# A change to a kernel

A Trainium2 kernel in raw Bass. Each change is traced through the code before it is run; then its result is given, and at the end why.

## The inputs

From the reference program:

~~~python
D_MODEL = 1024
BATCH = 1
SEQ = 256
DEPTH = 1
GRID_W = 64
CTX_LEN = 256
N_MIXERS = 4
N_MOD = 6
EPS = 1e-6
FFN_HIDDEN = -(-8 * D_MODEL // (3 * 256)) * 256
GLA_HEADS = 4
GLA_QK = D_MODEL // 2
GLA_VD = D_MODEL
GLA_DK = GLA_QK // GLA_HEADS
GLA_DV = GLA_VD // GLA_HEADS
GLA_RANK = 16
GLA_GATE_NORM = 16.0
GLA_CHUNK = 64
GLA_IN = 2 * GLA_QK + GLA_VD + D_MODEL + 2 * GLA_RANK
HY_SHORT = 3
HY_BANDS = 16
HY_EMB = 1 + 2 * HY_BANDS
HY_FILTER_DIM = 64
HY_DECAY_TARGET = 1e-2
HY_FAST_DECAY = 0.3
HY_SLOW_DECAY = 1.5
ML_HEADS = 4
ML_INNER = 2 * D_MODEL
ML_DH = ML_INNER // ML_HEADS
ML_BLOCK = 4
ML_NBLOCKS = ML_INNER // ML_BLOCK
ML_CONV = 3
ML_CHUNK = 64
S5_GROUP = 16
S5_GROUPS = D_MODEL // S5_GROUP
S5_STATE = 64
S5_DT_MIN = 1e-3
S5_DT_MAX = 1e-1
N_GLA = (DEPTH + 3) // N_MIXERS
N_HY = (DEPTH + 2) // N_MIXERS
N_ML = (DEPTH + 1) // N_MIXERS
N_S5 = DEPTH // N_MIXERS
CHUNK = 64
A_HEADS = 8
A_DK = 128
A_DV = 128
A_CONV = 4
A_W = A_HEADS * A_DV
B_HEADS = 16
def setup_inputs(seed=0):
    out = dict(first_inputs(seed))
    for name, value in second_inputs(seed + 1).items():
        if name != "x":
            out[name + "_2"] = value
    return out
def setup_inputs(seed=0):
    import zlib
    import numpy as np
    out = dict(_drawn_inputs(seed))
    spreads = {}
    factors = {'gla_norm_g': 5.529,
     'b_ada_2': 3.086,
     'b_gate_2': 8.0,
     'a_log_2': 5.908,
     'norm_a_2': 8.0,
     'rel_bias_2': 5.005,
     'ln1_b_2': 2.781,
     'b_conv_ffn_2': 7.932,
     'ln2_b_2': 2.849}
    for name, (base, spread) in spreads.items():
        noise = np.random.default_rng([zlib.crc32(name.encode()), seed]).standard_normal(out[name].shape)
        drawn = base * np.exp(spread * noise) if base else spread * noise
        out[name] = jnp.asarray(drawn.astype(out[name].dtype))
    for name, factor in factors.items():
        out[name] = (out[name] * factor).astype(out[name].dtype)
    return out
~~~

## The kernel

This version passes the check below. Parts that the changes do not touch are left out, as marked.

~~~python
from contextlib import ExitStack
import concourse.bass as bass
from concourse import mybir
import numpy as np
F32 = mybir.dt.float32
F32R = mybir.dt.float32r
I32 = mybir.dt.int32
ALU = mybir.AluOpType
ACT = mybir.ActivationFunctionType
AX_X = mybir.AxisListType.X
P = 128
D = 1024
KT = D // P
T = 256
# ... lines 15 to 20 left out
DH, DDK = 8, 128
BH, BDH = 16, 64
# ... lines 23 to 26 left out
RAW, PARTS, TURNS = 6, 4, 4
LAYERS = [("mod_first", "R", 8), ("gla_k", "SAA", 2), ("gla_v", "SAA", 4), ("gla_q", "S", 2),
          ("gla_r", "S", 4), ("gla_out", "SA", 4), ("ffn_in", "SA", 22),
          ("ffn_out", "SA", 2), ("ffn_out_rest", "S", 9), ("qkv", "S", 12), ("z", "S", 4),
          ("band_q", "S", 4), ("band_k", "S", 4), ("band_v", "S", 4), ("gates", "S", 8),
          ("branch_a", "S", 4), ("branch_b", "S", 4), ("mix", "S", 4), ("up", "S", 22),
          ("down", "S", 11)]
def plan_stream():
    stream, first, count_of = [], {}, {"S": 0, "R": 0, "A": 0}
    turn = 0
    for layer, pattern, count in LAYERS:
        first[layer] = (count_of["S"], turn)
        for _ in range(count):
            for kind in pattern:
# ... lines 41 to 47 stand in the diff
           ("ln2_g_2", 8), ("ln2_b_2", 8), ("conv_ffn_2", 132), ("b_conv_ffn_2", 44)]
COL, NCOL = {}, 0
for _name, _n in COLUMNS:
# ... lines 51 to 53 left out
N_SPLIT = sum(count * pattern.count("S") for _, pattern, count in LAYERS)
# ... lines 55 to 72 left out
    [("solve_copied", 9)],
]
FILL = {"q_sums": 4, "k_sums": 8, "gates_spread": 12, "betas_spread": 14, ("products", 0): 16, (0, 0): 20, (0, 5): 21,
# ... lines 76 to 81 stand in the diff
    with ExitStack() as ctx:
        def sb(name, shape, dt=F32, scope=ctx):
            return scope.enter_context(nc.sbuf_tensor(name, shape, dt))
        signals = {}
        def S(name):
            if name not in signals:
                signals[name] = ctx.enter_context(nc.semaphore(name))
            return signals[name]
        PB = ctx.enter_context(nc.psum_tensor("panel_banks", [P, TURNS, 512], F32))
# ... lines 91 to 119 left out
        def col(name, i=0, n=1):
            return cols[:, COL[name] + i:COL[name] + i + n]
        with ExitStack() as scope:
            hhi = sb("act_hi", [P, 16, T], F32R, scope)
            hlo = sb("act_lo", [P, 16, T], F32R, scope)
# ... lines 125 to 145 left out
        with ExitStack() as scope:
# ... lines 147 to 151 left out
            g_x = take(8, 2 * T)
# ... lines 153 to 156 left out
            g_e3 = take(8, 2 * T)
# ... lines 158 to 183 left out
        with ExitStack() as scope:
# ... lines 185 to 200 left out
            h3 = take(KT, T, at_=m_at + 10240)
# ... lines 202 to 208 left out
            od = take(DH, T, at_=m_at + 4096)
# ... lines 210 to 215 left out
            ga = take(16, T, at_=m_at + 14336)
            ya = take(KT, T, at_=m_at + 18432)
            yb = take(KT, T, at_=m_at + 20480)
            ob = take(KT, T, at_=m_at + 22528)
        block = ctx.enter_context(nc.Block())
        @block.sync
        def _(sp):
# ... lines 223 to 233 left out
        def _(pool):
            made = [0]
            def step(ins):
# ... lines 237 to 281 left out
        def _(pe):
            split = [0]
            turn = [0]
# ... lines 285 to 289 left out
            def take_turn():
                t = turn[0]
                turn[0] += 1
                if t >= TURNS:
                    pe.wait_ge(S("panel_evacuated"), t - TURNS + 1)
                return t % TURNS
# ... lines 296 to 301 left out
            def quarter(j, h, m, b, x_unit, nf=1, ready=None):
# ... lines 303 to 310 left out
                if m:
                    ins.then_inc(S("multiplied"), 1)
            def panel(j, x_unit, nf=1, ready=None):
                b = [take_turn() for _ in range(nf)]
                for h in range(2):
                    open_half(j, h)
                    for m in range(2):
                        quarter(j, h, m, b, x_unit, nf, ready)
# ... lines 319 to 326 left out
            def token_panel(j, x_unit, tiles):
                b = [take_turn() for _ in range(len(tiles) // 2)]
                for h in range(2):
# ... lines 330 to 332 left out
                    ins.then_inc(S("multiplied"), 1)
# ... lines 334 to 371 left out
            pair = lambda k: 2 * k
# ... lines 373 to 377 left out
            for i in range(8):
                if i >= 3:
                    pe.wait_ge(S("gate_biased"), i - 2)
# ... lines 381 to 390 left out
            pe.wait_ge(S("gate_biased"), 8)
# ... lines 392 to 409 left out
            pe.wait_ge(S("panel_evacuated"), 18)
# ... lines 411 to 449 left out
            def norm_part(name, count, r, src, bank=0, signal="norm_sum"):
                pe.wait_ge(S(name), count + r + 1)
# ... lines 452 to 456 left out
            single = lambda k: k
# ... lines 458 to 471 left out
            for i in range(22):
                panel(j, single, ready=None if i else "h2_lo")
# ... lines 474 to 486 stand in the diff
                                             start=(f == 0 and m % 2 == 0), stop=(f == FT - 1))
                        ins.then_inc(S("multiplied"), 1)
                    j += 1
                return j
            j = project_hidden(j, first["ffn_out"][1], "hidden_lo")
# ... lines 492 to 494 left out
            for i in range(12):
                panel(j, single, ready=None if i else "h3_lo")
# ... lines 497 to 516 left out
            def fill(step):
                while filled[0] < FILL.get(step, 0):
                    q = filled[0]
                    if q % 4 == 0:
# ... lines 521 to 527 stand in the diff
                        if q % 2:
                            ins.then_inc(S("multiplied"), 1)
                    filled[0] += 1
            for i in range(4):
                if i == 3:
                    qk_norm(0)
                panel(j, single)
                j += 1
            fill("q_sums")
# ... lines 537 to 562 left out
            for t in range(2):
# ... lines 564 to 574 left out
                for p, (name, lhs, rhs) in enumerate(steps):
                    for sem, count in SOLVE_WAITS[p]:
                        pe.wait_ge(S(sem), count + t * SOLVE_COUNTS[sem])
                    bank = 2 * (p % 2)
# ... lines 579 to 631 left out
                    ins.then_inc(S("state_step"), 1)
            j += 12
            pe.wait_ge(S("delta_squares"), 4)
# ... lines 635 to 640 stand in the diff
                r = slice(BDH * (h % 2), BDH * (h % 2) + BDH)
                if h >= 2:
                    pe.wait_ge(S("band_shifted"), 2 * (h - 1))
                pe.matmul(MB[:, h % 2, 0:P], bq[r, h // 2, 0:P], bk[r, h // 2, 0:P], start=True, stop=True)
                pe.matmul(MB[:, h % 2, P:384], bq[r, h // 2, P:T], bk[r, h // 2, :], start=True, stop=True)\
                    .then_inc(S("band_scores"), 1)
            def band_values(h):
                pe.wait_ge(S("band_probs"), h + 1)
                if h >= 2:
                    pe.wait_ge(S("probs_turned"), h - 1)
                for n in range(3):
# ... lines 652 to 661 stand in the diff
                          skip_group_check=True).then_inc(S("band_out"), 1)
            band_scores(0)
            band_scores(1)
            for h in range(BH):
                band_values(h)
# ... lines 667 to 677 stand in the diff
                panel(j, upper)
                j += 1
            pe.wait_ge(S("ob_lo"), 1)
            for _ in range(4):
                panel(j, single)
                j += 1
            for i in range(4):
                panel(j, upper, ready=None if i else "merged_lo")
# ... lines 686 to 701 left out
        def _(act):
            def exp_table():
                act.preload_act_table_set("natural_log_exp_and_others")
# ... lines 705 to 713 left out
            def then(ins):
                steps[0] += 1
                ins.then_inc(S("act_step"), 1)
                act.wait_ge(S("act_step"), steps[0])
            def upper_half(v):
                while done[0] <= min(v, 2 * N_SPLIT - 1):
# ... lines 720 to 722 left out
                    if v_ >= PARTS:
                        act.wait_ge(S("multiplied"), v_ - PARTS + 1)
# ... lines 725 to 727 left out
            def upper_parts(j):
                upper_half(2 * j + 1)
            def product(j):
                upper_half(2 * j + 4)
                act.wait_ge(S("multiplied"), 2 * j + 2)
            def factor(out_, sums, n, which, name):
                then(act.activation(out_, sums, ACT.Ln, scale=1.0 / n, bias=eps[:, which:which + 1]))
                act.activation(out_, out_, ACT.Exp, scale=-0.5).then_inc(S(name), 1)
# ... lines 736 to 740 left out
            exp_table()
# ... lines 742 to 746 left out
            for a in range(N_ROWS):
                if a == TURNS:
                    act.wait_ge(S("norm_sum"), 1)
# ... lines 750 to 755 stand in the diff
                    .then_inc(S("h1_hi"), 1)
            for k in range(KT):
                for s in range(2):
                    act.wait_ge(S("h1_scaled"), 2 * k + s + 1)
                    o = h1[:, k, s * T:s * T + T]
                    ins = act.activation(o, o, ACT.Identity, bias=modc[:, k, s:s + 1])
# ... lines 762 to 768 left out
            for i in range(2):
                product(j)
                for m in range(2):
                    act.activation(g_k[:, 2 * i + m, :], PB[:, (2 * j + m) % TURNS, :], ACT.Copy)\
                        .then_inc(S("panel_evacuated"), 1)
                upper_parts(j + 2)
                j += 1
            for i in range(4):
                product(j)
                for m in range(2):
                    act.activation(g_v[:, 2 * m:2 * m + 2, i * GDV:i * GDV + GDV],
                                   PB[:, (2 * j + m) % TURNS, :].rearrange("p (a b) -> p a b", a=2), ACT.Copy)\
# ... lines 781 to 793 stand in the diff
                nonlocal turn
                turn += 1
                return PB[:, (turn - 1) % TURNS, :]
            def pair(b):
                return b.rearrange("p (a b) -> p a b", a=2)
            for i in range(2):
                product(j)
                act.activation(g_q[:, 2 * i:2 * i + 2, :], pair(bank()), ACT.Copy).then_inc(S("panel_evacuated"), 1)
                upper_parts(j + 2)
                j += 1
            act.wait_ge(S("cumulated"), 1)
            act.activation(g_e1, g_x[:, :, 0:T], ACT.Exp, scale=1 / 16).then_inc(S("gate_exp"), 1)
            act.activation(g_e2, g_x[:, :, 0:T], ACT.Exp, scale=-1 / 16).then_inc(S("gate_exp"), 1)
            upper_parts(j + 2)
            act.wait_ge(S("end_diff"), 1)
            act.activation(g_e3, g_e3, ACT.Exp, scale=1 / 16).then_inc(S("gate_exp"), 1)
            for i in range(4):
                product(j)
                act.activation(g_r[:, 2 * i:2 * i + 2, :], pair(bank()), ACT.Silu).then_inc(S("panel_evacuated"), 1)
# ... lines 813 to 815 left out
            for n in range(8):
                t, half = (2, 3, 0, 1)[n // 2], n % 2
                act.wait_ge(S("keys_transposed"), n + 1)
                act.activation(g_kt[:, t, half * 4:half * 4 + 4, :].rearrange("p a b -> p (a b)"),
                               MB[:, n % 4, :], ACT.Copy).then_inc(S("keys_turned"), 1)
# ... lines 821 to 828 left out
            def upper_tiles(name, src, done_name, base=0, ready=0, bias=None):
                for k in range(KT):
# ... lines 831 to 833 left out
                    else:
                        ins = act.activation(hhi[:, base + k, :], src(k), ACT.Identity, bias=bias(k))
                    ins.then_inc(S(done_name), 1)
            upper_tiles("gla_gated", lambda k: g_o[:, k // 2, k % 2, :], "gla_hi")
            def evacuate_scaled(b, r, scale):
                act.activation(sq2[:, 2 * r:2 * r + 2, :], pair(b), ACT.Square).then_inc(S("squares"), 1)
                for m in range(2):
                    f = 2 * r + m
                    ins = act.activation(y1[:, f, :], b[:, m * T:m * T + T], ACT.Identity, scale=scale[:, f:f + 1])
# ... lines 843 to 851 stand in the diff
            act.wait_ge(S("accumulated"), 32)
            act.dma_start(cwide[:], bass.AP(c_rows.tensor, D, [[0, P], [1, D]])).then_inc(S("c_landed"), 16)
            act.wait_ge(S("norm_sum"), 2)
            factor(rs[:, 0:T], MB[:, 0, 0:T], D, 0, "norm_factor")
            for r in range(4):
# ... lines 857 to 862 stand in the diff
            widen_c(2)
            def hidden_upper(i, name):
                act.wait_ge(S(name), i + 1)
                act.activation(fhi[:, i, :], f_g[:, i % 2, :], ACT.Copy).then_inc(S("panel_evacuated"), 1)
            for i in range(22):
                product(j)
                act.activation(f_s[:, i % 2, :], bank()[:, 0:T], ACT.Silu).then_inc(S("hidden_silu"), 1)
                upper_parts(j + 2)
# ... lines 871 to 878 left out
            act.wait_ge(S("multiplied"), 2 * j)
            banks = [bank() for _ in range(4)]
            for r in range(4):
                act.activation(sq2[:, 2 * r:2 * r + 2, :], pair(banks[r]), ACT.Square).then_inc(S("squares"), 1)
            act.wait_ge(S("gains_ready"), 2)
            for r in range(4):
                for m in range(2):
                    f = 2 * r + m
                    ins = act.activation(y1[:, f, :], banks[r][:, m * T:m * T + T], ACT.Identity,
                                         scale=gcol[:, f:f + 1])
                ins.then_inc(S("panel_evacuated"), 1)
# ... lines 890 to 893 left out
            act.activation(hm[:, 0, :], MB[0:DH, 0, 0:T], ACT.Sigmoid).then_inc(S("rows_act"), 1)
# ... lines 895 to 899 left out
            act.activation(hrow[:, 0:1], hrow[:, 0:1], ACT.Exp).then_inc(S("rows_act"), 1)
            act.wait_ge(S("rows_ready"), 2)
            act.activation(hm[:, 3, :], hm[:, 5, :], ACT.Exp).then_inc(S("rows_act"), 1)
            for i in range(12):
                product(j)
                b = bank()
                for m in range(2):
                    ins = act.activation(cy[:, i % 2, m, :], b[:, m * T:m * T + T], ACT.Identity,
                                         scale=col("conv_a_2", 72 + 2 * i + m))
# ... lines 909 to 911 left out
                act.activation(qkv[:, 2 * i:2 * i + 2, :], cy[:, i % 2, :, :], ACT.Silu)\
                    .then_inc(S("panel_evacuated"), 1)
                j += 1
            for i in range(4):
                product(j)
                act.activation(zs[:, 2 * i:2 * i + 2, :], pair(bank()), ACT.Silu).then_inc(S("panel_evacuated"), 1)
                upper_parts(j + 2)
                if i < 2:
                    act.wait_ge(S("panel_evacuated"), first["z"][1])
# ... lines 921 to 939 stand in the diff
            factor(rs2, all_banks, 1, 0, "qk_factor")
            tend("q_sums")
# ... lines 942 to 944 left out
            tend("k_sums")
            act.wait_ge(S("rows_spread"), 1)
            act.activation(flat(eg), all_banks, ACT.Exp).then_inc(S("eg_ready"), 1)
            act.wait_ge(S("decay_diff"), 1)
            act.activation(dm, dm, ACT.Exp).then_inc(S("decay_exp"), 1)
# ... lines 950 to 961 left out
            for c in range(NCH):
                rows = slice(CHUNK * (c % 2), CHUNK * (c % 2) + CHUNK)
                cs = slice(c * CHUNK, c * CHUNK + CHUNK)
                tend(("begun", c))
                tend(("predicted", c))
                act.wait_ge(S("corrected"), c + 1)
                act.activation(vn[rows, :], flat(MB[rows, 2:4, :]), ACT.Copy).then_inc(S("v_new"), 1)
                tend(("corrected", c))
                act.wait_ge(S("delta_out"), c + 1)
# ... lines 971 to 979 stand in the diff
            src = bass.AP(rel_bias.tensor, 0, [[1, 64], [REL, BH], [1, T - 64]])
            act.dma_start(bx[0:64, :, 64:T], src).then_inc(S("bias_landed"), 16)
            def band_exp(h):
                act.wait_ge(S("band_negmax"), h + 1)
                for n, (a, b) in enumerate(((0, P), (P, 384))):
                    act.activation(bp[:, h % 2, a:b], bp[:, h % 2, a:b], ACT.Exp, bias=bst[:, h % 2, 2 + n:3 + n],
                                   accum_out=bst[:, h % 2, 4 + n:5 + n]).then_inc(S("band_exp"), 1)
            band_exp(0)
            for h in range(BH):
                if h + 1 < BH:
                    band_exp(h + 1)
                act.wait_ge(S("probs_transposed"), h + 1)
# ... lines 992 to 1011 stand in the diff
                act.wait_ge(S("merged"), i + 1)
                act.activation(hhi[:, 8 + 2 * i:10 + 2 * i, :], ya[:, 2 * i:2 * i + 2, :], ACT.Copy)\
                    .then_inc(S("merged_hi"), 1)
            for dst in (ya, yb):
                for i in range(4):
# ... lines 1017 to 1026 stand in the diff
                for m in range(2):
                    f = 2 * i + m
                    ins = act.activation(y3[:, f, :], b[:, m * T:m * T + T], ACT.Identity,
                                         scale=mod2[:, 16 + f:17 + f])
                ins.then_inc(S("panel_evacuated"), 1)
                upper_parts(j + 2)
                j += 1
            def layer_norm(count, name, dst, done_name):
                act.wait_ge(S("ln_sum"), count)
                act.activation(rs[:, 0:T], MB[:, 0, 0:T], ACT.Copy, scale=1.0 / D).then_inc(S("ln_mean"), 1)
                for r in range(4):
                    act.wait_ge(S("ln_centred"), 4 * count + r - 3)
                    act.activation(sq2[:, 2 * r:2 * r + 2, :], y3[:, 2 * r:2 * r + 2, :], ACT.Square)\
                        .then_inc(S("ln_squares"), 1)
                act.wait_ge(S("ln_var"), count)
                factor(rs[:, T:2 * T], MB[:, 1, 0:T], D, 1, "ln_factor")
                for k in range(KT):
                    act.wait_ge(S("ln_scaled"), 8 * (count - 1) + k + 1)
# ... lines 1045 to 1048 left out
            def h4_upper(k):
                act.wait_ge(S("h4_ready"), k + 1)
                act.activation(hhi[:, k, :], h2[:, k, :], ACT.Copy).then_inc(S("h4_hi"), 1)
# ... lines 1052 to 1054 left out
            for i in range(22):
                product(j)
                b = bank()
                for m in range(2):
                    ins = act.activation(f_u[:, i % 2, m, :], b[:, m * T:m * T + T], ACT.Identity,
                                         scale=col("conv_ffn_2", 88 + 22 * m + i),
                                         bias=col("b_conv_ffn_2", 22 * m + i))
# ... lines 1062 to 1073 left out
            act.wait_ge(S("multiplied"), 2 * j)
            for r in range(4):
                b = bank()
                for m in range(2):
                    f = 2 * r + m
                    ins = act.activation(y3[:, f, :], b[:, m * T:m * T + T], ACT.Identity,
                                         scale=mod2[:, 40 + f:41 + f])
                ins.then_inc(S("panel_evacuated"), 1)
            layer_norm(2, "ln2_b_2", f_out, "out_ready")
        @block.vector
        def _(dve):
            done = [0]
            steps = [0]
            def then(ins):
                steps[0] += 1
                ins.then_inc(S("dve_step"), 1)
                dve.wait_ge(S("dve_step"), steps[0])
            def lower_half(v):
                while done[0] <= min(v, 2 * N_SPLIT - 1):
                    v_, (j, h) = done[0], divmod(done[0], 2)
                    u = 2 * place[("S", j)] + h
                    dve.wait_ge(S("upper_ready"), v_ + 1)
                    dve.tensor_tensor(wlo[:, v_ % PARTS, :], raw[:, u % RAW, :],
                                      whi[:, v_ % PARTS, :].bitcast(F32), ALU.subtract)\
                        .then_inc(S("parts_ready"), 1)
                    done[0] += 1
            def lower_parts(j):
                lower_half(2 * j + 1)
            def flat(v):
                return v.rearrange("p a b -> p (a b)")
            def lower(dst, full, upper, name):
                dve.tensor_tensor(dst, full, upper.bitcast(F32), ALU.subtract).then_inc(S(name), 1)
# ... lines 1106 to 1110 left out
            def accumulate(count=1):
                for _ in range(count):
# ... lines 1113 to 1116 left out
                    for h in range(2):
                        u = 2 * place[("A", n)] + h
                        dst = modc[:, 16 + 2 * n + h, 0:1] if n < 16 else mod2[:, 2 * n - 32 + h:2 * n - 31 + h]
                        dve.wait_ge(S(f"landed{u % RAW}"), 16 * (u // RAW + 1))
                        dve.tensor_tensor_reduce(raw[:, u % RAW, :], raw[:, u % RAW, :], cwide[:], 1.0, 0.0,
                                                 ALU.mult, ALU.add, dst).then_inc(S("accumulated"), 1)
# ... lines 1123 to 1128 stand in the diff
            for s in range(2):
                ins = dve.scalar_tensor_tensor(sc_a[:, s, :], modc[:, 8:16, s], 1.0, col("norm_g", 0, 8),
                                               ALU.add, ALU.mult)
            then(ins)
            dve.wait_ge(S("norm_factor"), 1)
            def h1_lower(k):
                dve.wait_ge(S("h1_hi"), k + 1)
                lower(flat(hlo[:, 2 * k:2 * k + 2, :]), h1[:, k, :], flat(hhi[:, 2 * k:2 * k + 2, :]), "h1_lo")
            for k in range(KT):
                for s in range(2):
                    dve.scalar_tensor_tensor(h1[:, k, s * T:s * T + T], (xt[:], xc)[s][:, k, :],
                                             sc_a[:, s, k:k + 1], rs[:, s * T:s * T + T], ALU.mult, ALU.mult)\
                        .then_inc(S("h1_scaled"), 1)
                if k >= 2:
# ... lines 1143 to 1149 stand in the diff
            lower_parts(1)
            for i in range(8):
                dve.wait_ge(S("gate_sum"), i + 1)
                dve.tensor_scalar(g_x[:, i, :], MB[:, i % 3, :], col("gla_b_gate", i), None, ALU.add)\
                    .then_inc(S("gate_biased"), 1)
            for j in range(2, 7):
                accumulate(2)
                lower_parts(j)
            for i in range(8):
                if i % 4 == 0:
                    dve.wait_ge(S("gate_soft"), i // 4 + 1)
                    x4, e4 = g_x[:, i:i + 4, :], g_e3[:, i:i + 4, :]
# ... lines 1162 to 1181 left out
            dve.wait_ge(S("panel_evacuated"), first["gla_r"][1])
# ... lines 1183 to 1220 left out
            for h in range(GH):
                dve.wait_ge(S("gla_squares"), h + 1)
                for v in range(2):
                    ins = dve.scalar_tensor_tensor(g_o[:, h, v, :], PB[:, h, v * T:v * T + T],
                                                   col("gla_norm_g", v), g_r[:, 2 * h + v, :], ALU.mult, ALU.mult)
                ins.then_inc(S("gla_read"), 1)
# ... lines 1227 to 1232 stand in the diff
                hi, lo = hhi[:, base + k, :].bitcast(F32), hlo[:, base + k, :]
                if bias is None:
                    ins = dve.tensor_tensor(lo, src, hi, ALU.subtract)
                else:
                    ins = dve.scalar_tensor_tensor(lo, src, bias, hi, ALU.add, ALU.subtract)
                ins.then_inc(S(name + "_lo"), 1)
            def staggered(make, split, behind=2, n=KT):
                for k in range(n + behind):
                    if k < n:
                        make(k)
                    if k >= behind:
                        split(k - behind)
            g_ot = lambda k: g_o[:, k // 2, k % 2, :]
            staggered(lambda k: dve.tensor_tensor(g_ot(k), g_ot(k), g_rs[:, k // 2, :], ALU.mult)
# ... lines 1247 to 1256 stand in the diff
            def add_normed(r):
                dve.wait_ge(S("dve_step"), steps[0])
                dve.tensor_tensor(group(xt, r), group(xt, r), group(y1, r), ALU.add).then_inc(S("x_new"), 1)
            def normed(count, r):
                if r == 0:
                    dve.wait_ge(S("norm_factor"), count)
# ... lines 1263 to 1265 left out
            then(dve.scalar_tensor_tensor(sc_a[:, 0, :], modc[:, 32:40, 0], 1.0, col("norm_g", 16, 8),
                                          ALU.add, ALU.mult))
            dve.wait_ge(S("panel_evacuated"), 22)
# ... lines 1269 to 1274 stand in the diff
                                                         rs[:, 0:T], ALU.mult, ALU.mult)
                      .then_inc(S("h2_scaled"), 1),
                      lambda k: lower_tile(k, h2[:, k, :], "h2", bias=modc[:, 24 + k, 0:1]))
            def hidden_lower(i, evacuated, name):
                dve.wait_ge(S("panel_evacuated"), evacuated + i + 1)
                lower(flo[:, i, :], f_g[:, i % 2, :], fhi[:, i, :], name)
            t0 = first["ffn_in"][1]
# ... lines 1282 to 1295 left out
            for i in range(11):
# ... lines 1297 to 1300 left out
                if i == 1:
                    dve.wait_ge(S("accumulated"), 80)
                    then(dve.tensor_tensor(modc[:, 40:48, 0], modc[:, 40:48, 0], col("mod_b", 40, 8), ALU.add))
                    dve.tensor_tensor(gcol[:], modc[:, 40:48, 0], col("norm_g", 24, 8), ALU.mult)\
                        .then_inc(S("gains_ready"), 1)
                    then(dve.tensor_tensor(mod2[:], mod2[:], col("b_ada_2", 0, 48), ALU.add))
                    then(dve.tensor_scalar(sc_a[:, 1, :], mod2[:, 8:16], 1.0, None, ALU.add))
            dve.wait_ge(S("panel_evacuated"), first["qkv"][1])
            def make_h3(k):
                if k % 2 == 0:
                    normed(4, k // 2)
                    add_normed(k // 2)
# ... lines 1313 to 1319 stand in the diff
            dve.wait_ge(S("rows_act"), 2)
            then(dve.scalar_tensor_tensor(hm[:, 6, :], hm[:, 1, :], 0.0, hm[:, 4, :], ALU.max, ALU.add))
            then(dve.tensor_scalar(hm[:, 1, :], hm[:, 6, :], hrow[:, 0:1], -1.0, ALU.mult, ALU.mult))
# ... lines 1323 to 1326 left out
            then(ins)
# ... lines 1328 to 1333 left out
            for i in range(12):
# ... lines 1335 to 1337 left out
                for s in range(1, 4):
                    for m in range(2):
                        o = cy[:, i % 2, m, s:T]
                        ins = dve.scalar_tensor_tensor(o, b[:, m * T:m * T + T - s],
                                                       col("conv_a_2", 24 * (3 - s) + 2 * i + m), o,
                                                       ALU.mult, ALU.add)
                    if s < 3:
                        then(ins)
                ins.then_inc(S("conv_done"), 1)
                lower_parts(j + 2)
                j += 1
# ... lines 1349 to 1359 stand in the diff
            tend("q_sums")
            dve.wait_ge(S("qk_factor"), 2)
            kc = qkv[:, 8:16, :]
            dve.tensor_tensor(flat(kc), flat(kc), rs2, ALU.mult).then_inc(S("qk_normed"), 1)
            tend("k_sums")
# ... lines 1365 to 1418 left out
            for c in range(NCH):
# ... lines 1420 to 1430 left out
                if c < NCH - 1:
                    if c:
                        dve.wait_ge(S("delta_out"), c + 1)
                        then(dve.tensor_tensor(st, st, over_tokens(gl_end[:, :, c], P), ALU.mult))
                    dve.wait_ge(S("state_step"), c + 1)
                    if c:
                        ins = dve.tensor_tensor(flat(st), flat(st), flat(MB[:, 0:2, :]), ALU.add)
                    else:
                        ins = dve.tensor_copy(flat(st), flat(MB[:, 0:2, :]))
                    ins.then_inc(S("delta_state"), 1)
                dve.wait_ge(S("panel_evacuated"), first["band_v"][1] + 2 * c + 2)
# ... lines 1442 to 1453 stand in the diff
                dve.wait_ge(S("band_scores"), h + 1)
                if h >= 2:
# ... lines 1456 to 1464 left out
            for h in range(BH):
                if h + 1 < BH:
                    band_shift(h + 1)
                dve.wait_ge(S("band_exp"), 2 * h + 2)
                then(dve.reciprocal(bst[:, h % 2, 6:8], bst[:, h % 2, 4:6]))
                for n, (a, b) in enumerate(((0, P), (P, 384))):
# ... lines 1471 to 1482 stand in the diff
                dve.wait_ge(S("panel_evacuated"), first["branch_b"][1] + i + 1)
                then(dve.tensor_tensor(group(yb, i), group(yb, i), ga[:, 8 + 2 * i:10 + 2 * i, :], ALU.mult))
                dve.tensor_tensor(group(ya, i), group(ya, i), group(yb, i), ALU.add).then_inc(S("merged"), 1)
            def residual(turn, r):
# ... lines 1487 to 1504 stand in the diff
                j += 1
            def layer_norm(count, gain, after=None):
                dve.wait_ge(S("ln_in"), 4 * count)
                dve.wait_ge(S("ln_mean"), count)
                for r in range(4):
                    dve.tensor_tensor(group(y3, r), group(y3, r), over_tiles(rs[:, 0:T], 2), ALU.subtract)\
                        .then_inc(S("ln_centred"), 1)
                dve.wait_ge(S("ln_centred"), 4 * count)
                dve.wait_ge(S("ln_factor"), count)
# ... lines 1514 to 1598 left out
def kernel(**inputs):
# ... lines 1600 to 1604 left out
    for name in _ARGS:
        v = laid[name]
        arrays[f"in_{name}"] = v
        args.append(nc.dram_tensor(f"in_{name}", v.shape, mybir.dt.from_np(v.dtype), kind="ExternalInput").ap())
    args.append(nc.dram_tensor("out_x", (P, KT, T), F32, kind="ExternalOutput").ap())
# ... lines 1610 to 1612 left out
~~~

## The check

Each version is built for the chip and then run in the instruction-level simulator with its race detector on. The run must end, and the outputs must be finite and agree with the reference within bounds. A version can fail by a data race, a semaphore race, a deadlock, NaN or inf, wrong values, a read of memory that it has not written, or a refusal by the build. The simulator fills memory that was never written with NaN and refuses most reads of bytes that still belong to an earlier tile.

## Change 1, to the kernel above

~~~diff
--- before.py
+++ after.py
@@ -41,7 +41,7 @@
                 stream.append((kind, count_of[kind]))
                 count_of[kind] += 1
         turn += {"gla_k": 2 * count, "gla_v": 2 * count, "mod_first": 0, "ffn_out": 4, "ffn_out_rest": 0, "band_v": 2 * count,
-                 "down": 4}.get(layer, count)
+                 "down": 4, "gates": count + BH // 4}.get(layer, count)
     return stream, first
 COLUMNS = [("c", 8), ("c_ctx", 8), ("mod_b", 48), ("norm_g", 32), ("gla_b_gate", 8), ("gla_norm_g", 2),
            ("b_ada_2", 48), ("b_gate_2", 16), ("conv_a_2", 96), ("norm_a_2", 1), ("ln1_g_2", 8), ("ln1_b_2", 8),
@@ -76,6 +76,14 @@
         (0, 8): 22, (0, 11): 23, ("products", 1): 25, (1, 0): 29, (1, 5): 30, (1, 8): 31, (1, 11): 32}
 for _c in range(NCH):
     FILL.update({("begun", _c): 33 + 4 * _c, ("predicted", _c): 34 + 4 * _c, ("corrected", _c): 36 + 4 * _c})
+FILL["delta_norm"] = 52
+FILL.update({("head", _h): 54 + 2 * _h for _h in range(12)})
+FILL["heads_done"] = 80
+def tended(step):
+    order = [s for s in FILL if isinstance(s, tuple) and (isinstance(s[0], int) or s[0] == "head")]
+    if step in order and order.index(step) not in (0, order.index(("head", 0))):
+        return FILL[order[order.index(step) - 1]]
+    return FILL.get(step, 0)
 def two_blocks(nc, panels, x, ctx_x, columns, c_rows, w_glr, w_gate, w_beta_a, head_rows, rel_bias, out):
     stream, first = plan_stream()
     place = {entry: n for n, entry in enumerate(stream)}
@@ -474,13 +482,15 @@
                 j += 1
             def project_hidden(j, first_turn, name):
                 turn[0] = first_turn
-                banks = [take_turn() for _ in range(4)]
+                banks = []
                 for i in range(11):
                     for h in range(2):
                         f = 2 * i + h
                         open_half(j, h)
                         pe.wait_ge(S(name), f + 1)
                         for m in range(KT):
+                            if f == 0 and m % 2 == 0:
+                                banks.append(take_turn())
                             ins = three_pass(PB[:, banks[m // 2], (m % 2) * T:(m % 2) * T + T],
                                              tuple(w[:, m * P:m * P + P] for w in parts_of(j, 4 * h)),
                                              (fhi[:, f, :], flo[:, f, :]),
@@ -521,7 +531,7 @@
                         held[:] = [take_turn()]
                     if q % 2 == 0:
                         open_half(j + q // 4, q // 2 % 2)
-                    if q < 32:
+                    if not 32 <= q < 48:
                         quarter(j + q // 4, q // 2 % 2, q % 2, held, single)
                     else:
                         ins = token_quarter(j + q // 4, q // 2 % 2, q % 2, held[0], single, (0, q % 2 * P))
@@ -635,6 +645,8 @@
             for b in range(4):
                 ins = pe.matmul(MB[:, b, :], ones[:, 0:P], odq[:, 2 * b:2 * b + 2, :], start=True, stop=True)
             ins.then_inc(S("delta_norm_sum"), 1)
+            j -= 12
+            fill("delta_norm")
             pe.wait_ge(S("delta_factor"), 1)
             pe.wait_ge(S("panel_evacuated"), first["gates"][1])
             def band_scores(h):
@@ -652,10 +664,13 @@
                     ins = pe.transpose(MB[:, 2 + h % 2, (0, P, 256)[n]:(0, P, 256)[n] + P],
                                        bp[:, h % 2, n * P:n * P + P], ident[:])
                 ins.then_inc(S("probs_transposed"), 1)
+            out_bank = []
             def band_out(h):
                 pe.wait_ge(S("probs_turned"), h + 1)
                 r = slice(BDH * (h % 2), BDH * (h % 2) + BDH)
-                o = PB[r, h // 4, (h // 2 % 2) * T:(h // 2 % 2) * T + T]
+                if h % 4 == 0:
+                    out_bank[:] = [take_turn()]
+                o = PB[r, out_bank[0], (h // 2 % 2) * T:(h // 2 % 2) * T + T]
                 vcols = slice(h * BDH, h * BDH + BDH)
                 pe.matmul(o[:, P:T], bv[:, 1, vcols], bpt[:, h % 2, 256:384], start=True, stop=True)
                 pe.matmul(o, bv[:, 0, vcols], bpt[:, h % 2, 0:T], start=False, stop=True,
@@ -667,11 +682,9 @@
                 if h + 2 < BH:
                     band_scores(h + 2)
                 band_out(h)
-            turn[0] = first["gates"][1]
-            pe.wait_ge(S("band_read"), 1)
-            for _ in range(8):
-                panel(j, single)
-                j += 1
+                fill(("head", h))
+            fill("heads_done")
+            j += 20
             pe.wait_ge(S("oa_lo"), 1)
             upper = lambda k: 8 + k
             for _ in range(4):
@@ -750,6 +763,7 @@
                     factor(rs[:], MB[:, 0, :], D, 0, "norm_factor")
                 act.wait_ge(S("row_product"), 2 * a + 2)
                 act.activation(mod_rows[:, a, :], PB[0:2, a % TURNS, 0:256], ACT.Copy).then_inc(S("rows_read"), 1)
+            upper_parts(0)
             def h1_upper(k):
                 act.wait_ge(S("h1_ready"), k + 1)
                 act.activation(hhi[:, 2 * k:2 * k + 2, :].rearrange("p a b -> p (a b)"), h1[:, k, :], ACT.Copy)\
@@ -781,13 +795,15 @@
                         .then_inc(S("panel_evacuated"), 1)
                 upper_parts(j + 2)
                 j += 1
+                x4, e4 = (v[:, i // 2 * 4:i // 2 * 4 + 4, :] for v in (g_x, g_e3))
+                if i == 0:
+                    act.wait_ge(S("gate_biased"), 8)
+                    exp_table()
+                if i % 2 == 0:
+                    then(act.activation(e4, x4, ACT.Abs))
+                if i in (1, 2):
+                    then(act.activation(e4, e4, ACT.Exp, scale=-1.0))
                 if i % 2:
-                    g4, e4 = (v[:, 2 * i - 2:2 * i + 2, :] for v in (g_x, g_e3))
-                    act.wait_ge(S("gate_biased"), 2 * i + 2)
-                    if i == 1:
-                        exp_table()
-                    then(act.activation(e4, g4, ACT.Abs))
-                    then(act.activation(e4, e4, ACT.Exp, scale=-1.0))
                     act.activation(e4, e4, ACT.Ln, bias=eps[:, 2:3]).then_inc(S("gate_soft"), 1)
             turn = first["gla_q"][1]
             def bank():
@@ -843,9 +859,12 @@
                 ins.then_inc(S("panel_evacuated"), 1)
             act.wait_ge(S("gains_ready"), 1)
             for i in range(4):
-                product(j)
+                if i < 2:
+                    product(j)
+                act.wait_ge(S("multiplied"), 2 * j + 2)
                 evacuate_scaled(bank(), i, gcol)
-                upper_parts(j + 2)
+                if i < 3:
+                    upper_parts(j + 2)
                 j += 1
             def flat(v):
                 return v.rearrange("p a b -> p (a b)")
@@ -857,6 +876,7 @@
                 act.wait_ge(S("x_new"), r + 1)
                 act.activation(sq2[:, 2 * r:2 * r + 2, :], xt[:, 2 * r:2 * r + 2, :], ACT.Square)\
                     .then_inc(S("squares"), 1)
+            upper_parts(j + 1)
             act.wait_ge(S("norm_sum"), 3)
             factor(rs[:, 0:T], MB[:, 0, 0:T], D, 0, "norm_factor")
             upper_tiles("h2_scaled", lambda k: h2[:, k, :], "h2_hi", bias=lambda k: modc[:, 24 + k, 0:1])
@@ -921,19 +941,19 @@
                     act.activation(sq3[:, 8 * i:8 * i + 8, :], qkv[:, 8 * i:8 * i + 8, :], ACT.Square)\
                         .then_inc(S("qk_squares"), 1)
                 j += 1
-            tended = [0]
+            taken = [0]
             def tend(step):
-                while 2 * tended[0] + 2 <= FILL.get(step, 0):
-                    g = tended[0]
+                while 2 * taken[0] + 2 <= tended(step):
+                    g = taken[0]
                     upper_half(2 * j + g + PARTS)
-                    if g % 2:
+                    if g % 2 and g < 24:
                         i = g // 2
                         act.wait_ge(S("multiplied"), 2 * j + g + 1)
                         dst = (bq, bk, bv)[i // 4]
                         dst = dst[:, :, i % 4 * 256:i % 4 * 256 + 256] if i >= 8 else dst[:, i % 4 * 2:i % 4 * 2 + 2, :]
                         act.activation(dst, pair(bank()), ACT.Copy, scale=BDH ** -0.5 if i < 4 else 1.0)\
                             .then_inc(S("panel_evacuated"), 1)
-                    tended[0] += 1
+                    taken[0] += 1
             exp_table()
             all_banks = MB[:].rearrange("p a b -> p (a b)")
             act.wait_ge(S("qk_sums"), 1)
@@ -971,9 +991,16 @@
                 b = bank().rearrange("p (a b) -> p a b", a=DH)
                 act.activation(odq[:, :, cs], b, ACT.Square).then_inc(S("delta_squares"), 1)
                 act.activation(od[:, :, cs], b, ACT.Copy).then_inc(S("panel_evacuated"), 1)
-            j += 12
             act.wait_ge(S("delta_norm_sum"), 1)
             factor(rs2, all_banks, DDK, 0, "delta_factor")
+            tend("delta_norm")
+            def evacuate_gates(i):
+                act.wait_ge(S("multiplied"), 2 * (j + 12 + i) + 2)
+                b = bank()
+                for m in range(2):
+                    ins = act.activation(ga[:, 2 * i + m, :], b[:, m * T:m * T + T], ACT.Identity,
+                                         bias=col("b_gate_2", 2 * i + m))
+                ins.then_inc(S("panel_evacuated"), 1)
             act.wait_ge(S("band_masked"), 1)
             src = bass.AP(rel_bias.tensor, 0, [[1, 64], [REL, BH], [1, T]])
             act.dma_start(bx[64:128, :, :], src).then_inc(S("bias_landed"), 16)
@@ -992,20 +1019,24 @@
                 if h >= 2:
                     act.wait_ge(S("band_out"), h - 1)
                 act.activation(bpt[:, h % 2, :], MB[:, 2 + h % 2, 0:384], ACT.Copy).then_inc(S("probs_turned"), 1)
-            act.wait_ge(S("band_out"), BH)
-            act.activation(flat(ob), PB[:].rearrange("p a b -> p (a b)"), ACT.Copy).then_inc(S("band_read"), 1)
-            for i in range(8):
-                if i == 1:
-                    act.wait_ge(S("delta_gated"), 1)
-                    act.activation(flat(hhi[:, 8:16, :]), flat(od), ACT.Copy).then_inc(S("oa_hi"), 1)
-                product(j)
-                b = bank()
-                for m in range(2):
-                    ins = act.activation(ga[:, 2 * i + m, :], b[:, m * T:m * T + T], ACT.Sigmoid,
-                                         bias=col("b_gate_2", 2 * i + m))
-                ins.then_inc(S("panel_evacuated"), 1)
-                upper_parts(j + 2)
-                j += 1
+                tend(("head", h))
+                g = h // 4
+                if h % 4 == 0 and g < 4:
+                    evacuate_gates(2 * g)
+                if h % 4 == 3:
+                    act.wait_ge(S("band_out"), h + 1)
+                    act.activation(ob[:, 2 * g:2 * g + 2, :], pair(bank()), ACT.Copy).then_inc(S("panel_evacuated"), 1)
+                    if g < 3:
+                        evacuate_gates(2 * g + 1)
+            tend("heads_done")
+            act.wait_ge(S("band_scores"), BH)
+            act.wait_ge(S("delta_gated"), 1)
+            act.activation(flat(hhi[:, 8:16, :]), flat(od), ACT.Copy).then_inc(S("oa_hi"), 1)
+            act.wait_ge(S("multiplied"), 2 * j + 40)
+            evacuate_gates(7)
+            j += 20
+            act.wait_ge(S("panel_evacuated"), first["branch_a"][1])
+            act.activation(ga, ga, ACT.Sigmoid).then_inc(S("gates_open"), 1)
             exp_table()
             act.activation(flat(hhi[:, 0:8, :]), flat(ob), ACT.Copy).then_inc(S("ob_hi"), 1)
             def merged_upper(i):
@@ -1017,10 +1048,13 @@
                     product(j)
                     act.activation(dst[:, 2 * i:2 * i + 2, :], pair(bank()), ACT.Copy)\
                         .then_inc(S("panel_evacuated"), 1)
+                    if dst is yb and i == 3:
+                        merged_upper(2)
+                        merged_upper(3)
                     upper_parts(j + 2)
                     j += 1
-            for i in range(4):
-                merged_upper(i)
+                    if dst is yb and i in (1, 2):
+                        merged_upper(i - 1)
             for i in range(4):
                 product(j)
                 b = bank()
@@ -1123,6 +1157,7 @@
             dve.wait_ge(S("constants"), CONSTANTS)
             dve.wait_ge(S("columns_landed"), 16)
             dve.wait_ge(S("x_landed"), 32)
+            lower_parts(0)
             dve.wait_ge(S("rows_turned"), 1)
             then(dve.tensor_tensor(modc[:, 0:16, :], MB[:, 1, 0:32].rearrange("p (a b) -> p a b", b=2),
                                    over_tokens(col("mod_b", 0, 16), 2), ALU.add))
@@ -1143,7 +1178,6 @@
                     h1_lower(k - 2)
             h1_lower(6)
             h1_lower(7)
-            lower_parts(0)
             dve.wait_ge(S("glr_sum"), 1)
             dve.tensor_copy(glr, MB[0:32, 0, :]).then_inc(S("glr_ready"), 1)
             accumulate(2)
@@ -1227,6 +1261,7 @@
             dve.wait_ge(S("gla_read"), 4)
             dve.tensor_tensor(gcol[:], modc[:, 16:24, 0], col("norm_g", 8, 8), ALU.mult)\
                 .then_inc(S("gains_ready"), 1)
+            lower_parts(13)
             dve.wait_ge(S("gla_factor"), 1)
             def lower_tile(k, src, name, base=0, bias=None):
                 dve.wait_ge(S(name + "_hi"), k + 1)
@@ -1247,10 +1282,10 @@
                       .then_inc(S("gla_gated"), 1),
                       lambda k: lower_tile(k, g_ot(k), "gla"))
             j = 12
-            lower_parts(13)
             for i in range(4):
                 accumulate()
-                lower_parts(j + 2)
+                if i < 3:
+                    lower_parts(j + 2)
                 j += 1
             def group(v, r):
                 return v[:, 2 * r:2 * r + 2, :]
@@ -1269,6 +1304,7 @@
             for r in range(4):
                 normed(2, r)
                 add_normed(r)
+            lower_parts(j + 1)
             dve.wait_ge(S("x_new"), 4)
             dve.wait_ge(S("norm_factor"), 3)
             staggered(lambda k: dve.scalar_tensor_tensor(h2[:, k, :], xt[:, k, :], sc_a[:, 0, k:k + 1],
@@ -1313,7 +1349,7 @@
                     dve.wait_ge(S("x_new"), 5 + k // 2)
                 dve.tensor_scalar(h3[:, k, :], xt[:, k, :], sc_a[:, 1, k:k + 1], mod2[:, k:k + 1],
                                   ALU.mult, ALU.add).then_inc(S("h3_ready"), 1)
-            staggered(make_h3, lambda k: lower_tile(k, h3[:, k, :], "h3"))
+            staggered(make_h3, lambda k: lower_tile(k, h3[:, k, :], "h3"), behind=1)
             dve.wait_ge(S("rows_act"), 1)
             dve.tensor_scalar(hm[:, 1, :], MB[0:DH, 0, T:2 * T], hrow[:, 1:2], None, ALU.add)\
                 .then_inc(S("rows_ready"), 1)
@@ -1349,11 +1385,11 @@
             for i in range(4):
                 lower_parts(j + 2)
                 j += 1
-            tended = [0]
+            taken = [0]
             def tend(step):
-                while 2 * tended[0] + 2 <= FILL.get(step, 0):
-                    lower_half(2 * j + tended[0] + PARTS)
-                    tended[0] += 1
+                while 2 * taken[0] + 2 <= tended(step):
+                    lower_half(2 * j + taken[0] + PARTS)
+                    taken[0] += 1
             dve.wait_ge(S("qk_factor"), 1)
             dve.scalar_tensor_tensor(flat(qkv[:, 0:8, :]), flat(qkv[:, 0:8, :]), DDK ** -0.5, rs2,
                                      ALU.mult, ALU.mult).then_inc(S("qk_normed"), 1)
@@ -1442,12 +1478,12 @@
                 oc = od[:, :, c * CHUNK:c * CHUNK + CHUNK]
                 dve.scalar_tensor_tensor(oc, oc, col("norm_a_2"), zs[:, :, c * CHUNK:c * CHUNK + CHUNK],
                                          ALU.mult, ALU.mult).then_inc(S("delta_scaled"), 1)
-            j += 12
             dve.wait_ge(S("delta_norm_sum"), 1)
             dve.memset(bx[0:64, :, 0:64], NEG).then_inc(S("band_masked"), 1)
             dve.wait_ge(S("delta_scaled"), 4)
             dve.wait_ge(S("delta_factor"), 1)
             dve.tensor_tensor(flat(od), flat(od), rs2, ALU.mult).then_inc(S("delta_gated"), 1)
+            tend("delta_norm")
             dve.wait_ge(S("delta_gated"), 1)
             dve.wait_ge(S("bias_landed"), 32)
             def band_shift(h):
@@ -1471,12 +1507,11 @@
                     ins = dve.tensor_scalar(bp[:, h % 2, a:b], bp[:, h % 2, a:b], bst[:, h % 2, 6 + n:7 + n],
                                             None, ALU.mult)
                 ins.then_inc(S("band_probs"), 1)
-            for i in range(8):
-                lower_parts(j + 2)
-                j += 1
-                if i == 1:
-                    dve.wait_ge(S("oa_hi"), 1)
-                    lower(flat(hlo[:, 8:16, :]), flat(od), flat(hhi[:, 8:16, :]), "oa_lo")
+                tend(("head", h))
+            tend("heads_done")
+            j += 20
+            dve.wait_ge(S("oa_hi"), 1)
+            lower(flat(hlo[:, 8:16, :]), flat(od), flat(hhi[:, 8:16, :]), "oa_lo")
             dve.wait_ge(S("ob_hi"), 1)
             lower(flat(hlo[:, 0:8, :]), flat(ob), flat(hhi[:, 0:8, :]), "ob_lo")
             def merge(i):
@@ -1487,18 +1522,26 @@
                 dve.wait_ge(S("panel_evacuated"), turn + r + 1)
                 dve.scalar_tensor_tensor(group(y3, r), group(xt, r), ALPHA, group(y3, r), ALU.mult, ALU.add)\
                     .then_inc(S("ln_in"), 1)
-            for i in range(8):
+            def merged_lower(i):
+                dve.wait_ge(S("merged_hi"), i + 1)
+                for k in (2 * i, 2 * i + 1):
+                    dve.tensor_tensor(hlo[:, 8 + k, :], ya[:, k, :], hhi[:, 8 + k, :].bitcast(F32), ALU.subtract)\
+                        .then_inc(S("merged_lo"), 1)
+            for i in range(4):
                 lower_parts(j + 2)
-                if i == 3:
-                    dve.wait_ge(S("panel_evacuated"), first["branch_b"][1])
-                    dve.tensor_tensor(ya, ya, ga[:, 0:8, :], ALU.mult)
-                j += 1
+                j += 1
+            dve.wait_ge(S("gates_open"), 1)
+            dve.wait_ge(S("panel_evacuated"), first["branch_b"][1])
+            then(dve.tensor_tensor(ya, ya, ga[:, 0:8, :], ALU.mult))
             for i in range(4):
+                if i < 3:
+                    lower_parts(j + 2)
                 merge(i)
-            for k in range(KT):
-                dve.wait_ge(S("merged_hi"), k // 2 + 1)
-                dve.tensor_tensor(hlo[:, 8 + k, :], ya[:, k, :], hhi[:, 8 + k, :].bitcast(F32), ALU.subtract)\
-                    .then_inc(S("merged_lo"), 1)
+                if i:
+                    merged_lower(i - 1)
+                j += 1
+            merged_lower(3)
+            lower_parts(j + 1)
             for i in range(4):
                 lower_parts(j + 2)
                 residual(first["mix"][1], i)
~~~

### Trace

1. Hunks in order.
 - Turn plan: "gates" takes 8 + 16//4 = 12 turns.
 - FILL gains "delta_norm" 52, ("head", h) 54+2h for h 0..11, "heads_done" 80; `tended(step)` is new.
 - PE: `project_hidden` takes its four PB turns lazily; `fill` covers quarters 48..79 (gates); `band_out` takes a turn per four heads; the `band_read` wait and the panel loop go.
 - ACT: early `upper_parts(0)`; Abs/Exp/Ln of g_e3 re-spread; gla_out weight splits moved; `taken`; gates evacuated by Identity into ga; ob evacuated per bank; `gates_open`; `merged_upper` interleaved.
 - DVE: `lower_parts(0)`, `(13)`, `(17)` moved; h3 stagger 1; gate tends; `merged_lower`.

2. Turn order. With T0 = first["gates"][1], PE takes G0 at "delta_norm" (q=48). Head 0 takes O0, then G1 (q=52); head 2 takes G2 (q=56); head 4 takes O1, then G3 (q=60); head 6 takes G4; head 8 takes O2, then G5; head 10 takes G6 (q=72); head 12 takes O3; "heads_done" takes G7 (q=76). That is twelve turns.
 ACT calls `bank()` as follows: h=0 G0; h=3 O0, G1; h=4 G2; h=7 O1, G3; h=8 G4; h=11 O2, G5; h=12 G6; h=15 O3; then G7. The sequences are identical, so each `panel_evacuated` increment names the right bank.

3. Can `take_turn` starve? It waits for t-3 evacuations.
 - O1 (T0+4) needs T0+1: G0, evacuated at ACT h=0.
 - G3 (T0+5) needs O0, evacuated at ACT h=3 behind `band_out` 4, which PE has issued by then.
 - G4 (T0+6) needs G1, and G1 ended at head 1.
 - O2 (T0+7) needs G2, whose last quarter 59 is in head 3.
 - G5 needs O1 (ACT h=7). G6 needs G3 (h=7, quarter 63 in head 5). O3 needs G4 (h=8, quarter 67 in head 7). G7 needs O2 (h=11).
 - In the other direction, ACT h=4 waits for G2, which PE finishes in head 3 without anything from ACT h=4.
 No cycle.

4. Weight halves. `tended` returns the previous key's count for ordered steps. At head h≥1 that is 52+2h, so g ≤ 25+h. ACT waits for half 25+h, which PE finished in head h-1, and halves through 29+h then exist. PE's head h needs half 26+h. Head 0 returns 54: g ≤ 26, and PE does half 26 after `band_out(0)`, for which ACT already gave `probs_turned` 1; halves through 29 exist from "delta_norm".
 After head 11 the count is 74, so halves through 40 exist, and G7 uses 38 and 39. "heads_done" reaches half 43, the first two branch_a panels.
 Earlier steps: (0,11) fills to 23, needing half 11, and products 0 gave through 11. ("products",1) fills to 25, needing half 12, and tended 22 gave through 14. (1,0) needs half 14, with through 15 present. (1,11) needs 15. All covered. DVE uses the same counts and trails `upper_ready`; its head-h tend follows `band_probs` h+1, so ACT and PE can proceed.

5. PE's j: the earlier `j += 12` is undone by `j -= 12`, and `j += 20` follows the last fill. ACT's wait `2 * (j + 12 + i) + 2` counts two `multiplied` per panel; `quarter` increments when its m is 1, which is q%2. This matches.

6. band_out in one bank: heads 4g..4g+3 use partition halves alternately and column halves by h//2%2. A later `start=True` clears bits only, not data, over the bank and the written quadrants (the Trainium skill, PSUM). The `start=False` matmul follows at once, so columns 0:P overwrite and P:T accumulate. Fill quarters between heads sit in other banks. ob index 2g + (h//2%2) equals the old flat layout.

7. Operand lifetimes. Gates read hhi/hlo tiles 0..7 (h3). Those are overwritten by `ob_hi`, after `multiplied` 2j+40 and the full `panel_evacuated`. hhi 8:16 receives od after `band_out` 16, `band_scores` 16 and `delta_gated`. DVE's lower parts follow `oa_hi` and `ob_hi`. Closed.
 ga and ob are now written while the band heads run, earlier than before. Their offsets are printed (14336 and 22528 above m_at), od and h3 do not overlap them; the places of bx, bp, bpt, bq, bk and bv are left out. That overlap cannot be settled from the printed lines. The delta buffers themselves are finished by `probs_transposed` 1.

8. Sigmoid in place: ACT waits `panel_evacuated` at first["branch_a"][1], covering all its own ga writes, and increments `gates_open`, which DVE waits on before `ya * ga`. The bias was already added by Identity. ob's copy follows the same wait.

9. Soft gate. i=0: Abs on tiles 0:4. i=1: Exp, Ln, `gate_soft` 1. i=2: Abs and Exp on 4:8. i=3: Ln, `gate_soft` 2. Each dependent pair has `then`. Does the earlier wait `gate_biased` 8 block? It stands after panel 2's product, and panel 2's lower parts come after DVE's eight biases, so it is already met.

10. Early splits. ACT's `upper_parts(0)` comes after the last `rows_read`, and DVE's `lower_parts(0)` precedes `rows_turned`; PE needs nothing from DVE between those. S0 is raw halves 16 and 17, whose slots are freed by row entry 5.

11. gla_out. The stream is S12 A12 S13 A13 S14 A14 S15 A15 S16 A16 S17 with three entries in raw. DVE order: 13, A12, 14, A13, 15, A14, 16, A15, 17. S14 needs A12, S15 A13, S16 A14, S17 A15: each earlier. ACT makes 14, 15, 16 in i=0..2 and 17 after the x squares, whose x_new comes before DVE's `lower_parts(17)`. For the moved `lower_parts(13)`, ACT's `product(11)` splits half 26 and the r loop's tail holds the rest; that tail is left out, but a split two panels ahead matches every neighbouring loop.

12. project_hidden: `banks` grows at f=0 for m 0, 2, 4, 6, before `banks[m // 2]` is used. The waits are the same as before, only later. h3 with `behind=1`: `split(0)` follows `make(1)`, while ACT needs only `h3_ready` 1.

13. Merge. DVE i=2 needs halves of panel b+4, which ACT splits at i=2 before `merged_upper(1)`. `merged_lower(1)` needs `merged_hi` 2, given there. ACT i=3 does `merged_upper` 2 and 3 after its evacuation, and DVE's i=3 has no `lower_parts` in the way. `lower_parts(j + 1)` then matches ACT's final `upper_parts(j + 2)`. hhi 8+ is rewritten only after branch_b products, so branch_a has finished reading it. `merged_lo` still totals 8.

14. Weighing. Counts, banks and waits agree throughout. The riskiest new access is PE's O/G bank reuse during the heads, closed by `pe.wait_ge(S("panel_evacuated"), t - TURNS + 1)` with matching orders. The early writes of ga and ob remain the residual doubt; an overlap there would be a race. The forecast is a pass.

Verdict before the run: it passes the check (chance of passing: 74 in 100).

### Result

The version passed the check.

## Why change 1 passed

A near version failed with a data race:

~~~text
RaceCondition: Single-core race (core 0)
READ(mix_work) without proper synchronization with prior op WRITE(mix_work) which is Activation instruction #534, but this READ is only synchronized with Activation instructions through #529.
Prior Instruction I-10157 : ACT Activation wait:S[multiplied]>=170 out=[dt.float32@mix_work_set+17920:[[25600, 128], [1, 256]]] in=[dt.float32@panel_banks_set+1536:[[2048, 128], [1, 256]], dt.float32@columns_set+168:[[475, 128], [1, 1]], 1, 0] func=ActivationFunctionType.Identity 
[cut]
~~~

From that version to this one (the hunks that bear on the fault; 6 others are left out):

~~~diff
--- before.py
+++ after.py
@@ -1032,4 +1036,5 @@
             evacuate_gates(7)
             j += 20
+            act.wait_ge(S("panel_evacuated"), first["branch_a"][1])
             act.activation(ga, ga, ACT.Sigmoid).then_inc(S("gates_open"), 1)
             exp_table()
~~~

The place most easily broken is the single Sigmoid over all sixteen ga tiles. It reads what `evacuate_gates(7)` has just written on the same engine. `act.wait_ge(S("panel_evacuated"), first["branch_a"][1])` keeps it right: the printed turns sum to 80 at gates and 92 at branch_a, and the twelfth of the added increments is gate panel 7's.

The near version lacks that line. Its message names an Identity write at mix_work 17920, from panel bank 1536/512 = 3, with bias column 168 and `multiplied` at least 170. b_gate_2 starts at column 154, so 168 is tile 14, panel 7 with m = 0. 170 = 2 × 65 + 40, with 65 panels before band_q. Turn 91 falls in bank 3. The reading instruction is cut; it is likely `act.activation(ga, ga, ACT.Sigmoid)`.

The deciding rule comes from the message: an engine's own earlier write, with no explicit drain between, needs a wait before it is read. The Trainium skill says the same of VectorE from measurement, and of a ScalarE accumulator output used as scale. This exact ScalarE pair is not run on a chip.

The trace in hindsight. The forecast was right. Step 8 decided it: it quotes the in-place Sigmoid, its wait on `panel_evacuated` and the coverage of ACT's own ga writes. Recounted: gate turns 80 to 91 with G7 the twelfth, FILL 76 after head 11, halves through 29+h at head h, and 65 panels before band_q. Step 14 ranked bank reuse as riskiest, while the near version broke at step 8's access. Step 7 left the places of bx, bp and bpt against ga and ob open, on left-out lines; the pass settles that for the simulator. Step 11 leaned on a left-out tail for half 27, which the pass also settles.

To carry over. When evacuations on ScalarE are followed by one in-place activation over the same buffer, check that the engine waits on a semaphore count that includes the last evacuation; queue order alone does not satisfy the race detector.
